# Loading of the causal chunk mask: float32 table staged in SBUF and converted to the uint8 predicate on chip

A Trainium2 kernel in raw Bass, reviewed for correctness before it was run.

## The reference

~~~python
import jax, jax.numpy as jnp
from jax import lax
import numpy as np
D_MODEL = 1024
BATCH = 1
SEQ = 512
DEPTH = 2
EPS = 1e-6
CHUNK = 64
HEAD_DIM = 128
HG_HEADS = D_MODEL // 2 // HEAD_DIM
HG_DK = HEAD_DIM
HG_DV = HEAD_DIM
HG_W = HG_HEADS * HG_DK
RET_HEADS = D_MODEL // 2 // HEAD_DIM
RET_DK = HEAD_DIM
RET_DV = HEAD_DIM
RET_W = RET_HEADS * RET_DK
EVEN_SPLITS = (HG_W, HG_W, HG_HEADS * HG_DV, HG_HEADS * HG_DV,
               RET_W, RET_W, RET_HEADS * RET_DV, RET_HEADS * RET_DV)
EVEN_MIX_W = HG_HEADS * HG_DV + RET_HEADS * RET_DV
GLA_HEADS = 4
GLA_K_W = D_MODEL // 2
GLA_V_W = D_MODEL
GLA_DK = GLA_K_W // GLA_HEADS
GLA_DV = GLA_V_W // GLA_HEADS
GLA_RANK = 16
GLA_GATE_NORM = 16.0
ODD_SPLITS = (GLA_K_W, GLA_K_W, GLA_V_W, GLA_V_W, GLA_RANK)
N_EXPERTS = 16
N_GROUPS = 4
EXPERTS_PER_GROUP = N_EXPERTS // N_GROUPS
TOP_K = 2
D_EXPERT = D_MODEL // 2
ROPE_BASE = 10000.0
N_EVEN = (DEPTH + 1) // 2
N_ODD = DEPTH // 2
kernel_name = "hybrid_hgrn2_retnet_gla_grouped_moe_adaln"
def split_cols(a, sizes):
    offs = np.cumsum(sizes)[:-1]
    return jnp.split(a, [int(o) for o in offs], axis=-1)
def rmsnorm(x, w):
    xf = x.astype(jnp.float32)
    y = xf * lax.rsqrt(jnp.mean(xf * xf, axis=-1, keepdims=True) + EPS) * w.astype(jnp.float32)
    return y.astype(x.dtype)
def head_rmsnorm(o, w, n_heads):
    B_, S, W = o.shape
    oh = o.reshape(B_, S, n_heads, W // n_heads)
    oh = oh * lax.rsqrt(jnp.mean(oh * oh, axis=-1, keepdims=True) + EPS)
    return oh.reshape(B_, S, W) * w.astype(jnp.float32)
def to_heads(a, n_heads):
    B_, S, W = a.shape
    return a.reshape(B_, S, n_heads, W // n_heads).transpose(0, 2, 1, 3)
def from_heads(o):
    B_, H, S, d = o.shape
    return o.transpose(0, 2, 1, 3).reshape(B_, S, H * d)
def rotary(x):
    S, dh = x.shape[2], x.shape[3]
    inv = ROPE_BASE ** (-jnp.arange(0, dh, 2, dtype=jnp.float32) / dh)
    ang = jnp.arange(S, dtype=jnp.float32)[:, None] * inv[None, :]
    cos, sin = jnp.cos(ang), jnp.sin(ang)
    x1, x2 = x[..., : dh // 2], x[..., dh // 2:]
    return jnp.concatenate([x1 * cos - x2 * sin, x2 * cos + x1 * sin], axis=-1)
def chunk_gated_linear_attention(q, k, v, log_g):
    f32 = jnp.float32
    B_, H, S, dk = q.shape
    dv = v.shape[-1]
    n = S // CHUNK
    q = q.astype(f32).reshape(B_, H, n, CHUNK, dk)
    k = k.astype(f32).reshape(B_, H, n, CHUNK, dk)
    v = v.astype(f32).reshape(B_, H, n, CHUNK, dv)
    lg = log_g.astype(f32)
    lg = lg.reshape(lg.shape[0], H, n, CHUNK, lg.shape[-1])
    b = jnp.cumsum(lg, axis=3)
    b_last = b[:, :, :, CHUNK - 1:, :]
    b_mid = b[:, :, :, CHUNK // 2 - 1: CHUNK // 2, :]
    causal = jnp.tril(jnp.ones((CHUNK, CHUNK), dtype=bool))
    scores = jnp.einsum('bhntk,bhnsk->bhnts', q * jnp.exp(b - b_mid), k * jnp.exp(b_mid - b))
    o_intra = jnp.einsum('bhnts,bhnsv->bhntv', jnp.where(causal, scores, 0.0), v)
    q_inter = q * jnp.exp(b)
    u = jnp.einsum('bhnsk,bhnsv->bhnkv', k * jnp.exp(b_last - b), v)
    decay = jnp.exp(b_last[:, :, :, 0, :])
    def step(state, inp):
        q_c, u_c, d_c = inp
        o_c = jnp.einsum('bhtk,bhkv->bhtv', q_c, state)
        return d_c[..., None] * state + u_c, o_c
    state0 = jnp.zeros((B_, H, dk, dv), f32)
    _, o_inter = lax.scan(step, state0, (jnp.moveaxis(q_inter, 2, 0),
                                          jnp.moveaxis(u, 2, 0),
                                          jnp.moveaxis(decay, 2, 0)))
    o = o_intra + jnp.moveaxis(o_inter, 0, 2)
    return o.reshape(B_, H, S, dv)
def even_mixer(h, w_in, lb, hg_norm_w, ret_norm_w, w_out):
    f32 = jnp.float32
    S = h.shape[1]
    proj = h @ w_in
    hq, hf, hi, hg, rq, rk, rv, rg = split_cols(proj, EVEN_SPLITS)
    f = lb + (1.0 - lb) * jax.nn.sigmoid(hf.astype(f32))
    o_hg = chunk_gated_linear_attention(
        to_heads(jax.nn.sigmoid(hq.astype(f32)), HG_HEADS),
        to_heads(1.0 - f, HG_HEADS),
        to_heads(hi, HG_HEADS),
        to_heads(jnp.log(f), HG_HEADS))
    o_hg = head_rmsnorm(from_heads(o_hg), hg_norm_w, HG_HEADS) * jax.nn.silu(hg.astype(f32))
    log_gamma = jnp.log1p(-jnp.exp2(-5.0 - jnp.arange(RET_HEADS, dtype=f32)))
    log_g = jnp.broadcast_to(log_gamma[None, :, None, None], (1, RET_HEADS, S, 1))
    q_r = rotary(to_heads(rq.astype(f32), RET_HEADS))
    k_r = rotary(to_heads(rk.astype(f32), RET_HEADS)) * (RET_DK ** -0.5)
    o_ret = chunk_gated_linear_attention(q_r, k_r, to_heads(rv, RET_HEADS), log_g)
    o_ret = head_rmsnorm(from_heads(o_ret), ret_norm_w, RET_HEADS) * jax.nn.silu(rg.astype(f32))
    o = jnp.concatenate([o_hg, o_ret], axis=-1).astype(h.dtype)
    return o @ w_out
def odd_mixer(h, w_in, w_a2, b_a2, gla_norm_w, w_out):
    f32 = jnp.float32
    proj = h @ w_in
    gq, gk, gv, gg, ga = split_cols(proj, ODD_SPLITS)
    log_a = jax.nn.log_sigmoid((ga @ w_a2 + b_a2).astype(f32)) / GLA_GATE_NORM
    o = chunk_gated_linear_attention(
        to_heads(gq.astype(f32) * (GLA_DK ** -0.5), GLA_HEADS),
        to_heads(gk, GLA_HEADS),
        to_heads(gv, GLA_HEADS),
        to_heads(log_a, GLA_HEADS))
    o = head_rmsnorm(from_heads(o), gla_norm_w, GLA_HEADS) * jax.nn.silu(gg.astype(f32))
    return o.astype(h.dtype) @ w_out
def grouped_moe(h, w_router, b_router, w_gate, w_up, w_down):
    f32 = jnp.float32
    B_, S, D = h.shape
    t = h.reshape(-1, D)
    probs = jax.nn.softmax((t @ w_router).astype(f32), axis=-1)
    sel = probs + b_router.astype(f32)
    group_score = sel.reshape(-1, N_GROUPS, EXPERTS_PER_GROUP).max(axis=-1)
    group_mask = jax.nn.one_hot(jnp.argmax(group_score, axis=-1), N_GROUPS, dtype=bool)
    expert_mask = jnp.repeat(group_mask, EXPERTS_PER_GROUP, axis=-1)
    _, top_i = lax.top_k(jnp.where(expert_mask, sel, -jnp.inf), TOP_K)
    top_w = jnp.take_along_axis(probs, top_i, axis=-1)
    top_w = top_w / jnp.sum(top_w, axis=-1, keepdims=True)
    combine = jnp.sum(jax.nn.one_hot(top_i, N_EXPERTS, dtype=f32) * top_w[..., None], axis=1)
    def expert(acc, inp):
        wg, wu, wd, cw = inp
        y = (jax.nn.silu(t @ wg) * (t @ wu)) @ wd
        return acc + cw[:, None] * y.astype(f32), None
    out, _ = lax.scan(expert, jnp.zeros(t.shape, f32), (w_gate, w_up, w_down, combine.T))
    return out.astype(h.dtype).reshape(B_, S, D)
def setup_inputs(seed: int = 0) -> dict:
    key = jax.random.key(seed)
    ks = jax.random.split(key, 24)
    nrm = jax.random.normal
    D = D_MODEL
    return {
        "x": nrm(ks[0], (BATCH, SEQ, D), jnp.float32),
        "c": nrm(ks[1], (BATCH, D), jnp.float32),
        "w_ada": nrm(ks[2], (DEPTH, D, 6 * D), jnp.float32) * (0.5 * D ** -0.5),
        "b_ada": nrm(ks[3], (DEPTH, 6 * D), jnp.float32) * 0.02,
        "norm_mix_w": 1.0 + 0.05 * nrm(ks[4], (DEPTH, D), jnp.float32),
        "norm_ffn_w": 1.0 + 0.05 * nrm(ks[5], (DEPTH, D), jnp.float32),
        "w_in_even": nrm(ks[6], (N_EVEN, D, sum(EVEN_SPLITS)), jnp.float32) * D ** -0.5,
        "hg_lb_logits": 0.1 * nrm(ks[7], (DEPTH + 1, HG_W), jnp.float32),
        "hg_norm_w": 1.0 + 0.05 * nrm(ks[8], (N_EVEN, HG_HEADS * HG_DV), jnp.float32),
        "ret_norm_w": 1.0 + 0.05 * nrm(ks[9], (N_EVEN, RET_HEADS * RET_DV), jnp.float32),
        "w_out_even": nrm(ks[10], (N_EVEN, EVEN_MIX_W, D), jnp.float32) * EVEN_MIX_W ** -0.5,
        "w_in_odd": nrm(ks[11], (N_ODD, D, sum(ODD_SPLITS)), jnp.float32) * D ** -0.5,
        "w_gla_a2": nrm(ks[12], (N_ODD, GLA_RANK, GLA_K_W), jnp.float32) * GLA_RANK ** -0.5,
        "b_gla_a2": 0.02 * nrm(ks[13], (N_ODD, GLA_K_W), jnp.float32),
        "gla_norm_w": 1.0 + 0.05 * nrm(ks[14], (N_ODD, GLA_V_W), jnp.float32),
        "w_out_odd": nrm(ks[15], (N_ODD, GLA_V_W, D), jnp.float32) * GLA_V_W ** -0.5,
        "w_router": nrm(ks[16], (D, N_EXPERTS), jnp.float32) * D ** -0.5,
        "b_router": 0.01 * nrm(ks[17], (N_EXPERTS,), jnp.float32),
        "w_gate": nrm(ks[18], (DEPTH, N_EXPERTS, D, D_EXPERT), jnp.float32) * D ** -0.5,
        "w_up": nrm(ks[19], (DEPTH, N_EXPERTS, D, D_EXPERT), jnp.float32) * D ** -0.5,
        "w_down": nrm(ks[20], (DEPTH, N_EXPERTS, D_EXPERT, D), jnp.float32) * D_EXPERT ** -0.5,
        "final_norm_w": 1.0 + 0.05 * nrm(ks[21], (D,), jnp.float32),
    }
def reference(x, c, w_ada, b_ada, norm_mix_w, norm_ffn_w, w_in_even, hg_lb_logits,
              hg_norm_w, ret_norm_w, w_out_even, w_in_odd, w_gla_a2, b_gla_a2,
              gla_norm_w, w_out_odd, w_router, b_router, w_gate, w_up, w_down,
              final_norm_w):
    lb_table = jnp.cumsum(jax.nn.softmax(hg_lb_logits.astype(jnp.float32), axis=0), axis=0)
    c_act = jax.nn.silu(c)
    for l in range(DEPTH):
        mod = c_act @ w_ada[l] + b_ada[l]
        sh1, sc1, g1, sh2, sc2, g2 = jnp.split(mod[:, None, :], 6, axis=-1)
        h = rmsnorm(x, norm_mix_w[l]) * (1.0 + sc1) + sh1
        j = l // 2
        if l % 2 == 0:
            y = even_mixer(h, w_in_even[j], lb_table[l], hg_norm_w[j], ret_norm_w[j], w_out_even[j])
        else:
            y = odd_mixer(h, w_in_odd[j], w_gla_a2[j], b_gla_a2[j], gla_norm_w[j], w_out_odd[j])
        x = x + g1 * y
        h = rmsnorm(x, norm_ffn_w[l]) * (1.0 + sc2) + sh2
        x = x + g2 * grouped_moe(h, w_router, b_router, w_gate[l], w_up[l], w_down[l])
    return rmsnorm(x, final_norm_w)
_drawn_inputs = setup_inputs
def setup_inputs(seed=0):
    import zlib
    import numpy as np
    out = dict(_drawn_inputs(seed))
    spreads = {}
    factors = {'hg_lb_logits': 25.04, 'b_gla_a2': 8.0, 'gla_norm_w': 2.93}
    for name, (base, spread) in spreads.items():
        noise = np.random.default_rng([zlib.crc32(name.encode()), seed]).standard_normal(out[name].shape)
        drawn = base * np.exp(spread * noise) if base else spread * noise
        out[name] = __import__('jax').numpy.asarray(drawn.astype(out[name].dtype))
    for name, factor in factors.items():
        out[name] = (out[name] * factor).astype(out[name].dtype)
    return out
~~~

## The kernel before

This version passed the check below.

Parts that the change does not touch are left out, as marked.

~~~python
from contextlib import ExitStack
import numpy as np
import concourse.bass as bass
from concourse import mybir
F32 = mybir.dt.float32
U32 = mybir.dt.uint32
U8 = mybir.dt.uint8
ALU = mybir.AluOpType
ACT = mybir.ActivationFunctionType
AX = mybir.AxisListType.X
P = 128
D = 1024
S = 512
DEPTH = 2
EPS = 1e-6
NT = S // P
KD = D // P
CHUNK = 64
NCH = S // CHUNK
HEADS = 4
E = 16
GROUPS = 4
EPG = E // GROUPS
DE = D // 2
KE = DE // P
UNIT = 8 * 512
NADA = 6 * D // 512
MAXOVER = 8
NLIST = E + MAXOVER + 2
GLA_RANK = 16
BIG = 100.0
CONST_WIDTHS = [("ident", 128), ("ones", 128), ("tri", 128), ("scanmask", 512), ("cos", 512), ("sin", 512),
                ("gamrow", 4 * 128), ("decay", 4 * 128), ("kdecay", 4), ("tokid", 4), ("iota_e", 16),
                ("iota_e_big", 16), ("iota_g_big", 4), ("iota_j", 8), ("eps", 1)]
CONST_AT = {}
NCONST = 0
for _name, _w in CONST_WIDTHS:
    CONST_AT[_name] = (NCONST, NCONST + _w)
    NCONST += _w
def gamma_powers():
    f32 = np.float32
    lg = np.log1p(-np.exp2(f32(-5.0) - np.arange(HEADS, dtype=f32))).astype(f32)
    return lg.astype(np.float64)
def constants():
    f32 = np.float32
    c = np.zeros((P, NCONST), f32)
    def put(name, v):
        a, b = CONST_AT[name]
        c[:, a:b] = v
    p = np.arange(P)
    t = np.arange(S)
    put("ident", np.eye(P))
    put("ones", 1.0)
    put("tri", (p[:, None] < p[None, :]))
    put("scanmask", (t % CHUNK != 0)[None, :])
    half = P // 2
    inv = f32(10000.0) ** (-np.arange(0, P, 2, dtype=f32) / f32(P))
    ang = (np.arange(S, dtype=f32)[:, None] * inv[None, :].astype(f32)).astype(f32)
    put("cos", np.cos(ang).T[p % half])
    put("sin", np.sin(ang).T[p % half] * np.where(p < half, -1.0, 1.0)[:, None])
    lg = gamma_powers()
    scale = float(P) ** -0.5
    put("gamrow", np.concatenate([np.exp(lg[h] * (p + 1)) for h in range(HEADS)])[None, :])
    dist = p[None, :] - p[:, None]
    put("decay", np.concatenate([np.where(dist >= 0, np.exp(lg[h] * dist) * scale, 0.0) for h in range(HEADS)], 1))
    put("kdecay", np.stack([np.exp(lg[h] * (P - 1 - p)) * scale for h in range(HEADS)], 1))
    put("tokid", p[:, None] + P * np.arange(NT)[None, :])
    put("iota_e", np.arange(E)[None, :])
    put("iota_e_big", np.arange(E)[None, :] + BIG)
    put("iota_g_big", np.arange(GROUPS)[None, :] + BIG)
    put("iota_j", np.arange(MAXOVER)[None, :])
    put("eps", EPS)
    s = p[:, None]
    tt = p[None, :]
    m = ((s // CHUNK == tt // CHUNK) & (s <= tt)).astype(np.uint8)
    return c, np.tile(m, (1, NT))
def schedule():
    phases = []
    st = [("ada", a) if k == 0 else ("adacol", a) for a in range(4) for k in range(2)]
    st.append(("norm", 0))
    nxt = [4]
    def adas(count):
        out = []
        first = nxt[0]
        pend = [a for a in range(first - 2, first) if a >= 4]
        out += [("adacol", a) for a in pend]
        out += [("ada", a) for a in range(first, first + count)]
        nxt[0] += count
        return out
    ret = [(s_, "ret", h) for h in range(HEADS) for s_ in ("prep", "A", "B", "C", "D")]
    hg = [("prep", "hg", 0)]
    for h in range(HEADS):
        hg += [("A", "hg", h)]
        if h + 1 < HEADS:
            hg += [("prep", "hg", h + 1)]
        hg += [("B", "hg", h), ("C", "hg", h), ("D", "hg", h)]
    core = ret + hg
    for kind in ("rq", "rk", "rv"):
        st += [("proj", kind, g) for g in range(4)] + adas(2)
    def take(n):
        out = []
        while n and core:
            out.append(core.pop(0))
            if out[-1][0] != "prep":
                n -= 1
        return out
    for kind, n in (("hf", 1), ("hq", 1), ("hi", 1), ("rg", 2), ("hg", 2)):
        if kind == "rg":
            while core and core[0][1] == "ret":
                st += take(1)
        for g in range(4):
            st.append(("proj", kind, g))
            if kind == "hg":
                continue
            st += take(n)
        if kind == "rg":
            st += take(99)
        st += adas(2)
    st.append(("gb", 0))
    st += [("proj", "wo0", g) for g in range(4)] + adas(2)
    st += [("proj", "wo1", g) for g in range(4)] + adas(2)
    st += [("adacol", a) for a in range(nxt[0] - 2, nxt[0])]
    assert nxt[0] == 2 * NADA, nxt
    phases.append(st)
    st = [("norm", 2), ("low", 0)]
    core = []
    core += [("prep", "gla", 0)]
    for h in range(HEADS):
        core += [("A", "gla", h)]
        if h + 1 < HEADS:
            core += [("prep", "gla", h + 1)]
        core += [("B", "gla", h), ("C", "gla", h), ("D", "gla", h)]
    for kind in ("gq", "gk", "gv0", "gv1"):
        st += [("proj", kind, g) for g in range(4)]
        if kind == "gk":
            st += [core.pop(0)]
    for kind in ("gg0", "gg1"):
        need = 2 if kind == "gg0" else 4
        while any(c[0] != "prep" and c[2] < need for c in core):
            st += [core.pop(0)]
        for g in range(4):
            st.append(("proj", kind, g))
            for _ in range(3):
                if core and kind == "gg0":
                    st.append(core.pop(0))
# ... lines 146 to 160 left out
GATES = {"hg": 0, "rg": 4, "gg0": 0, "gg1": 4}
FILLS = {"ret": [[0, 1, 2]], "hg": [[0, 1, 2, 3, 4, 5, 6]], "gla": [[0, 1, 2, 3], [4, 5, 6]]}
# ... lines 163 to 170 left out
W_COLS = {"hq": 0, "hf": 1, "hi": 2, "hg": 3, "rq": 4, "rk": 5, "rv": 6, "rg": 7,
# ... lines 172 to 196 left out
def trunk(nc, x, c, w_ada, b_ada, norm_mix_w, norm_ffn_w, w_in_even, hg_lb_logits, hg_norm_w, ret_norm_w,
          w_out_even, w_in_odd, w_gla_a2, b_gla_a2, gla_norm_w, w_out_odd, w_router, b_router, w_gate, w_up,
          w_down, final_norm_w, consts, cmask, out):
    phases = number(schedule())
    units = ring_units(schedule())
    gamma = np.exp(gamma_powers() * P)
    with ExitStack() as ctx:
        def sb(name, shape, dt=F32):
            return ctx.enter_context(nc.sbuf_tensor(name, shape, dt))
        def sem(name):
            return ctx.enter_context(nc.semaphore(name))
        def dram(name, shape, dt=F32):
            return nc.dram_tensor(name, shape, dt, kind="Internal").ap()
        ring = sb("ring", [P, 6, UNIT])
        X = sb("X", [P, NT, D])
        HT = sb("HT", [P, KD, S])
        OT = sb("OT", [P, KD, S])
        XN = OT[:, :, :].rearrange("p k s -> p (k s)").rearrange("p (t d) -> p t d", t=NT)
        MX = sb("MX", [P, 6 * 2048])
        SC = ring[:, 4:6, :].rearrange("p a b -> p (a b)")
        C = sb("C", [P, NCONST])
        CM = sb("CM", [P, S], U8)
        VC = sb("VC", [P, 168])
        MOD = sb("MOD", [P, 2 * 48])
        AM = sb("AM", [P, 4, KD])
        WR = sb("WR", [P, KD, E])
        BR = sb("BR", [P, E])
        cact = sb("cact", [P, KD])
        lb = sb("lb", [P, 3, 4])
        lbs = sb("lbs", [P, 4, 4])
        stat = sb("stat", [P, 4, NT])
        smal = sb("smal", [P, 2, 4, NCH])
        PS = ctx.enter_context(nc.psum_tensor("PS", [P, 8, 512], F32))
        def K(name):
            a, b = CONST_AT[name]
            return C[:, a:b]
        ident = K("ident")
        ones = K("ones")
        slot = [ring[:, s, :].rearrange("p (k n) -> p k n", k=8) for s in range(6)]
        slot_down = [ring[:, s, :].rearrange("p (k n) -> p k n", k=KE) for s in range(6)]
        at = [0]
        def sc(n):
            at[0] += n
            assert at[0] <= 2 * UNIT
            return SC[:, at[0] - n:at[0]]
        EB = [sc(512), sc(512)]
        BB = sc(512)
        KTS = sc(512).rearrange("p (i n) -> p i n", i=NT)
        SM = sc(512)
        SQ = sc(1024).rearrange("p (a n) -> p a n", a=2)
        RR = sc(512)
        shared = at[0]
        KB = [sc(512), sc(512)]
        SMR = sc(512)
        STH = sc(1024).rearrange("p (c n) -> p c n", c=8)
        SW = sc(512)
        ACC = [sc(512), sc(512)]
        at[0] = shared
        STG = sc(2048).rearrange("p (c n) -> p c n", c=8)
        at[0] = shared
        rows1 = sc(128)
        rows2 = sc(128)
        def mx(k, n=1):
            return MX[:, k * 512:(k + n) * 512]
        def four(k):
            return MX[:, k * 512:(k + 4) * 512].rearrange("p (h n) -> p h n", h=4)
        FH, QH, VH, QR, KR_, VR = four(0), four(4), four(8), four(12), four(16), four(20)
        QG, KG, LA = four(0), four(4), four(16)
        VG = MX[:, 8 * 512:16 * 512].rearrange("p (t n) -> p t n", t=NT)
        A2 = MX[0:GLA_RANK, 20 * 512:21 * 512]
        GA = MX[0:GLA_RANK, 21 * 512:22 * 512]
        WT = MX[:, 22 * 512:22 * 512 + KD * GLA_RANK].rearrange("p (k n) -> p k n", k=KD)
        GB = mx(0, 2)
        DG = mx(2)
        JUNK = mx(3, 2)
        FW = mx(13, 2)
        G = [mx(5, 2), mx(7, 2)]
        GT = [mx(9, 2).rearrange("p (k n) -> p k n", k=KD), mx(11, 2).rearrange("p (k n) -> p k n", k=KD)]
        SG = mx(13)
        AA = mx(14)
        AT = mx(15).rearrange("p (k n) -> p k n", k=KE)
        Y = [mx(16, 2), mx(18, 2)]
        YG = [[mx(5, 2), mx(7, 2)], [mx(9, 2), mx(11, 2)]]
        RT = MX[:, 20 * 512:24 * 512].rearrange("p (n i e) -> p n i e", n=32, i=NT)
        ZERO = mx(22, 2)
        lists_rows = MX[0:NLIST, 23 * 512:23 * 512 + P]
        small = sb("small", [P, 12, NT])
        slots = sb("slots", [P, 2, NT], U32)
        rowt = sb("rowt", [P, 8, E])
        ctrlf = sb("ctrlf", [P, 1 + NLIST])
        ctrl = sb("ctrl", [P, 1 + NLIST], U32)
        lists = sb("lists", [P, NLIST], U32)
        cur = sb("cur", [P, 2], U32)
        xn_dram = [dram(f"xn_dram{l}", [S, D]) for l in range(DEPTH)]
        y_dram = dram("y_dram", [(E + MAXOVER) * P, D])
        list_dram = [dram(f"list_dram{l}", [NLIST * P, 1]) for l in range(DEPTH)]
        consts_in = sem("consts_in")
        x_in = sem("x_in")
        rows_in = sem("rows_in")
        cols_in = sem("cols_in")
        lists_zeroed = sem("lists_zeroed")
        zero_set = sem("zero_set")
        unit_in = [[sem(f"unit_in{l}_{s}") for s in range(4)] for l in range(DEPTH)]
        tail_in = sem("tail_in")
        fw_in = sem("fw_in")
        out_done = sem("out_done")
        dve_step = sem("dve_step")
        act_step = sem("act_step")
        rowsT = sem("rowsT")
        rows_copied = sem("rows_copied")
        c_ready = sem("c_ready")
        lbmax_ready = sem("lbmax_ready")
        lbexp_ready = sem("lbexp_ready")
        ada_acc = sem("ada_acc")
        ada_col = sem("ada_col")
        ada_stored = sem("ada_stored")
        squares = sem("squares")
        var_ready = sem("var_ready")
        std_ready = sem("std_ready")
        xn_ready = sem("xn_ready")
        hT_psum = sem("hT_psum")
        hT_act = sem("hT_act")
        hT_dve = sem("hT_dve")
        proj_done = sem("proj_done")
        gate_silu = sem("gate_silu")
        taken = [sem("taken0"), sem("taken1")]
        rotated = sem("rotated")
        fin_ready = sem("fin_ready")
        low_done = sem("low_done")
        low_copied = sem("low_copied")
        low_z = sem("low_z")
        low_biased = sem("low_biased")
        low_ln = sem("low_ln")
        f_ready = sem("f_ready")
        lnf_ready = sem("lnf_ready")
        mid_ready = sem("mid_ready")
        exp_ready = sem("exp_ready")
        qk_ready = sem("qk_ready")
        scores_done = sem("scores_done")
        keysT_done = sem("keysT_done")
        masked = sem("masked")
        keys_copied = sem("keys_copied")
        u_done = sem("u_done")
        states_ready = sem("states_ready")
        o_done = sem("o_done")
        o_squared = sem("o_squared")
        o_sum = sem("o_sum")
        o_rstd = sem("o_rstd")
        o_stored = sem("o_stored")
        diag_ready = sem("diag_ready")
        gb_psum = sem("gb_psum")
        gb_ready = sem("gb_ready")
        logits_done = sem("logits_done")
        logits_shifted = sem("logits_shifted")
        logits_exp = sem("logits_exp")
        picks_ready = sem("picks_ready")
# ... lines 353 to 377 left out
        ADA_SRC = [w_ada[a // NADA, :, (a % NADA) * 512:(a % NADA) * 512 + 512].rearrange("(k p) n -> p k n", p=P)
# ... lines 379 to 398 left out
        LAST_CORE = [8, 12]
        EXPERT = [("gateA", w_gate, D, 0, 0), ("upA", w_up, D, 0, 1), ("downA", w_down, DE, 0, 2),
# ... lines 401 to 447 left out
        @block.gpsimd
        def _(pool):
            regs = [pool.alloc_register(f"pool_r{k}") for k in range(6)]
            nc.gpsimd.memset(ZERO, 0.0).then_inc(zero_set, 1)
            pool.wait_ge(zero_set, 1)
            for l in range(DEPTH):
                pool.dma_start(list_dram[l].rearrange("(c p) o -> c (p o)", p=P), lists_rows).then_inc(lists_zeroed, 16)
            for k in range(E, E + MAXOVER):
                pool.dma_start(y_dram[k * P:(k + 1) * P, :], ZERO).then_inc(lists_zeroed, 16)
            for l in range(DEPTH):
                ml = m[l]
                pool.wait_ge(lists_zeroed, 16 * (DEPTH + MAXOVER))
                pool.wait_ge(slots_ready, l + 1)
                tok = K("tokid")
                n = 0
                for i in range(NT):
                    for k in range(2):
                        pool.indirect_dma_start(list_dram[l], bass.IndirectOffsetOnAxis(ap=slots[:, k, i:i + 1], axis=0),
                                                tok[:, i:i + 1], None).then_inc(ids_scattered, 16)
                        n += 1
                pool.wait_ge(ids_scattered, 16 * 8 * (l + 1))
                pool.dma_start(lists_rows, list_dram[l].rearrange("(c p) o -> c (p o)", p=P)).then_inc(lists_in, 16)
                pool.wait_ge(ctrl_ready, l + 1)
                pairs = pool.value_load(ctrl[0:1, 0:1], min_val=E // 2 - 1, max_val=(E + MAXOVER) // 2 - 1) + 1
                pool.wait_ge(lists_ready, l + 1)
                pool.wait_ge(xn_stored, 16 * (l + 1))
                def gather(col, b, done_cur):
                    nc.gpsimd.tensor_copy(cur[:, b:b + 1], lists[:, col]).then_inc(ml["cur_set"], 1)
                    pool.wait_ge(lists_ready, l + 1)
                    pool.wait_ge(ml["cur_set"], done_cur)
                    pool.indirect_dma_start(G[b], None, xn_dram[l],
                                            bass.IndirectOffsetOnAxis(ap=cur[:, b:b + 1], axis=0)
                                            ).then_inc(ml["rows_gatheredA" if b == 0 else "rows_gatheredB"], 16)
                gather(slice(0, 1), 0, 1)
                gather(slice(1, 2), 1, 2)
                with pool.Fori(0, pairs) as i:
                    for b in range(2):
                        r_tr = keep(pool, regs[0], i * 4 + (2 * b + 2))
                        r_cur = keep(pool, regs[1], i * 2 + (b + 3))
                        r_y = keep(pool, regs[2], i * 4 + (2 * b + 2))
                        r_row = keep(pool, regs[3], i * (2 * P) + b * P)
                        r_col = keep(pool, regs[4], i * 2 + (b + 2))
                        pool.wait_ge(lists_ready, l + 1)
                        pool.wait_ge(ml["rowsT_done"], r_tr)
                        gather(bass.ds(r_col, 1), b, r_cur)
                        pool.wait_ge(lists_ready, l + 1)
                        pool.wait_ge(ml["y_ready"], r_y)
                        pool.dma_start(y_dram[bass.ds(r_row, P), :], Y[b]
                                       ).then_inc(ml["y_storedA" if b == 0 else "y_storedB"], 16)
                last = keep(pool, regs[5], pairs * 16)
                more = keep(pool, regs[0], pairs * 16 + 16)
                more4 = keep(pool, regs[1], pairs * 4 + 2)
                pool.wait_ge(slots_ready, l + 1)
                pool.wait_ge(ml["y_storedA"], last)
                pool.wait_ge(ml["y_storedB"], last)
                pool.wait_ge(ml["rows_gatheredA"], more)
                pool.wait_ge(ml["rows_gatheredB"], more)
                pool.wait_ge(ml["rowsT_done"], more4)
                for i in range(NT):
                    if i >= 2:
                        pool.wait_ge(combined, NT * l + i - 1)
                    for k in range(2):
                        pool.indirect_dma_start(YG[i % 2][k], None, y_dram,
                                                bass.IndirectOffsetOnAxis(ap=slots[:, k, i:i + 1], axis=0)
                                                ).then_inc(yg_in[2 * (i % 2) + k], 16)
        @block.scalar
        def _(act):
            me = Chain(act, act_step)
            a = nc.scalar.activation
            act.dma_start(C[:, :], consts).then_inc(consts_in, 16)
            act.dma_start(CM[:, :], cmask).then_inc(consts_in, 16)
            rv = lambda t, w: t.rearrange("a (r w) -> (a r) w", w=w)
            act.dma_start(rows1[0:96, :], rv(b_ada, P)).then_inc(rows_in, 16)
            act.dma_start(rows1[96:112, :], rv(norm_mix_w, P)).then_inc(rows_in, 16)
            act.dma_start(rows1[112:128, :], rv(norm_ffn_w, P)).then_inc(rows_in, 16)
            at_ = 0
            for t in (c, hg_lb_logits, hg_norm_w, ret_norm_w, b_gla_a2, gla_norm_w):
                r = t.shape[0] * t.shape[1] // P
                act.dma_start(rows2[at_:at_ + r, :], rv(t, P)).then_inc(rows_in, 16)
                at_ += r
            act.dma_start(WR[:, :, :], w_router.rearrange("(k p) n -> p k n", p=P)).then_inc(cols_in, 16)
            act.dma_start(BR[:, :], b_router.rearrange("(o n) -> o n", o=1).to_broadcast([P, E])).then_inc(cols_in, 16)
            act.wait_ge(rows_copied, 1)
            a(cact[:, :], VC[:, 128:136], ACT.Silu).then_inc(c_ready, 1)
            act.wait_ge(lbmax_ready, 1)
            a(lb[:, :, :], lb[:, :, :], ACT.Exp).then_inc(lbexp_ready, 1)
            def norm(n):
                if n == 0:
                    act.wait_ge(x_in, 16)
                else:
                    act.wait_ge(x_ready, n)
                for i in range(NT):
                    me.link(a(JUNK, X[:, i, :], ACT.Square, accum_out=stat[:, 0, i:i + 1]))
                a(stat[:, 0, :], stat[:, 0, :], ACT.Copy).then_inc(squares, 1)
                act.wait_ge(var_ready, n + 1)
                a(stat[:, 2, :], stat[:, 1, :], ACT.Sqrt).then_inc(std_ready, 1)
            def to_hT(n, n_ht):
                shift = (n // 2) * 48 + (n % 2) * 24
                for k in range(0, KD, 2):
                    act.wait_ge(hT_psum, KD * n_ht + k + 1)
                    a(HT[:, k, :], PS[:, k % 2, :], ACT.Identity, bias=MOD[:, shift + k:shift + k + 1],
                      scale=AM[:, n, k:k + 1]).then_inc(hT_act, 1)
            def gate_rows(n):
                for half in range(2):
                    act.wait_ge(gb_psum, 2 * n + half + 1)
                    a(GB[:, half * 512:half * 512 + 512], PS[:, 7, :], ACT.Copy).then_inc(gb_ready, 1)
            for l in range(DEPTH):
                for (kind, *arg), n in phases[l]:
                    if kind == "norm":
                        norm(arg[0])
                        to_hT(arg[0], arg[0])
                    elif kind == "low":
                        act.wait_ge(low_done, 1)
                        a(GA, PS[0:GLA_RANK, 7, :], ACT.Copy).then_inc(low_copied, 1)
                        for h in range(HEADS):
                            act.wait_ge(low_biased, h + 1)
                            me.link(a(EB[0], EB[0], ACT.Abs))
                            me.link(a(EB[0], EB[0], ACT.Exp, scale=-1.0))
                            a(EB[0], EB[0], ACT.Ln, bias=1.0).then_inc(low_ln, 1)
                    elif kind == "proj":
                        name, g = arg
                        bank = PS[:, n % 2, :]
                        if name in ("rq", "rk"):
                            dst = QR if name == "rq" else KR_
                            ri = rot_index(name, g)
                            act.wait_ge(proj_done, n + 1)
                            if ri:
                                act.wait_ge(rotated, ri)
                            me.add(a(dst[:, g, :], bank, ACT.Copy))
                            me.add(a(SW[64:128, :], bank[0:64, :], ACT.Copy))
                            a(SW[0:64, :], bank[64:128, :], ACT.Copy).then_inc(taken[n % 2], 1)
                        elif name in ("hf", "hq"):
                            act.wait_ge(proj_done, n + 1)
                            a((FH if name == "hf" else QH)[:, g, :], bank, ACT.Sigmoid).then_inc(taken[n % 2], 1)
                        elif name in GATES:
                            act.wait_ge(proj_done, n + 1)
                            a(bank, bank, ACT.Silu).then_inc(gate_silu, 1)
                        elif name in ("gq", "gk"):
                            act.wait_ge(proj_done, n + 1)
                            a((QG if name == "gq" else KG)[:, g, :], bank, ACT.Copy).then_inc(taken[n % 2], 1)
                    elif kind == "prep":
# ... lines 589 to 595 left out
                        F = FH if what == "hg" else LA
# ... lines 597 to 616 left out
                            a(SQ[:, d, :], PS[:, 6 + d, :], ACT.Square).then_inc(o_squared, 1)
                    elif kind == "D":
                        what, h = arg
                        dv = 256 if what == "gla" else 128
                        act.wait_ge(o_sum, n + 1)
                        me.link(a(RR, PS[:, 2, :], ACT.Ln, bias=K("eps"), scale=1.0 / dv))
                        a(RR, RR, ACT.Exp, scale=-0.5).then_inc(o_rstd, 1)
                    elif kind == "gb":
                        gate_rows(arg[0])
                n_ = 2 * l + 1
                ml = m[l]
                norm(n_)
                act.wait_ge(xn_ready, n_ + 1)
                act.dma_start(xn_dram[l].rearrange("(t p) d -> p t d", p=P), XN).then_inc(xn_stored, 16)
                to_hT(n_, n_)
                act.wait_ge(logits_shifted, l + 1)
                a(RT[:, 0, :, :], RT[:, 0, :, :], ACT.Exp).then_inc(logits_exp, 1)
                gate_rows(n_)
                regs = [act.alloc_register(f"act{l}_r{k}") for k in range(4)]
                act.wait_ge(ctrl_ready, l + 1)
                pairs = act.value_load(ctrl[0:1, 0:1], min_val=E // 2 - 1, max_val=(E + MAXOVER) // 2 - 1) + 1
                shift = l * 48 + 24
                def rows_out(b, v):
                    act.wait_ge(ml["rowsT_done"], v)
                    for k in range(4):
                        ins = a(GT[b][:, k, :], PS[:, 0, k * P:(k + 1) * P], ACT.Identity,
                                bias=MOD[:, shift + k:shift + k + 1], scale=AM[:, n_, k:k + 1])
                    ins.then_inc(ml["gt_act"], 1)
                rows_out(0, 1)
                with act.Fori(0, pairs) as i:
                    i2 = keep(act, regs[0], i * 2)
                    i4 = keep(act, regs[1], i * 4)
                    for b in range(2):
                        act.wait_ge(ml["gate_done"], i2 + (b + 1))
                        act.wait_ge(ml["prod_done"], i4 + 2 * b)
                        a(SG, PS[:, 2, :], ACT.Silu).then_inc(ml["silu_done"], 1)
                        rows_out(1 - b, i4 + (2 * b + 3))
                        for f in range(2):
                            act.wait_ge(ml["prodT_done"], i4 + (2 * b + f + 1))
                            a(AT[:, 2 * f:2 * f + 2, :],
                              PS[:, 5, f * 256:(f + 1) * 256].rearrange("p (k n) -> p k n", k=2),
                              ACT.Copy).then_inc(ml["prodT_copied"], 1)
            norm(4)
            for i in range(NT):
                act.wait_ge(fin_ready, i + 1)
                act.dma_start(out[0, i * P:(i + 1) * P, :], XN[:, i, :]).then_inc(out_done, 16)
            act.wait_ge(out_done, 16 * NT)
        def took(layer, name, g):
            n = next(k for step, k in phases[layer] if step == ("proj", name, g))
            return taken[n % 2], n // 2 + 1
        @block.vector
        def _(dve):
            me = Chain(dve, dve_step)
            v = nc.vector
            tt, ts, stt = v.tensor_tensor, v.tensor_scalar, v.scalar_tensor_tensor
            dve.wait_ge(rowsT, 1)
            v.tensor_copy(VC[:, :], PS[:, 0, 0:168]).then_inc(rows_copied, 1)
            dve.wait_ge(rows_copied, 1)
            L = VC[:, 136:148].rearrange("p (r h) -> p r h", r=3)
            me.link(tt(lbs[:, 0, :], L[:, 0, :], L[:, 1, :], ALU.max))
            me.link(tt(lbs[:, 1, :], lbs[:, 0, :], L[:, 2, :], ALU.max))
            tt(lb[:, :, :], L, lbs[:, 1:2, :].to_broadcast([P, 3, 4]), ALU.subtract).then_inc(lbmax_ready, 1)
            dve.wait_ge(lbexp_ready, 1)
            me.link(tt(lbs[:, 2, :], lb[:, 0, :], lb[:, 1, :], ALU.add))
            me.link(tt(lbs[:, 3, :], lbs[:, 2, :], lb[:, 2, :], ALU.add))
            me.link(v.reciprocal(lbs[:, 2, :], lbs[:, 3, :]))
            me.link(tt(lbs[:, 0, :], lb[:, 0, :], lbs[:, 2, :], ALU.mult))
            me.link(ts(lbs[:, 1, :], lbs[:, 0, :], -1.0, 1.0, ALU.mult, ALU.add))
            dve.wait_ge(c_ready, 1)
            dve.wait_ge(consts_in, 32)
            n_core = 0
            def norm(n):
                dve.wait_ge(squares, n + 1)
                ts(stat[:, 1, :], stat[:, 0, :], 1.0 / D, EPS, ALU.mult, ALU.add).then_inc(var_ready, 1)
                dve.wait_ge(std_ready, n + 1)
                me.link(v.reciprocal(stat[:, 3, :], stat[:, 2, :]))
                if n >= 2:
                    dve.wait_ge(xn_stored, 16 * (n // 2))
                if n == 4:
                    dve.wait_ge(fw_in, 16)
                    for i in range(NT):
                        stt(XN[:, i, :], X[:, i, :], stat[:, 3, i:i + 1], FW, ALU.mult, ALU.mult).then_inc(fin_ready, 1)
                    return
                base = (n // 2) * 48 + (n % 2) * 24
                w = VC[:, 96 + 16 * (n % 2) + KD * (n // 2):][:, 0:KD]
                me.add(stt(AM[:, n, :], MOD[:, base + KD:base + 2 * KD], 1.0, w, ALU.add, ALU.mult))
                for i in range(NT):
                    ins = ts(XN[:, i, :], X[:, i, :], stat[:, 3, i:i + 1], None, ALU.mult)
                    if i < NT - 1:
                        me.add(ins)
                ins.then_inc(xn_ready, 1)
                me.wait()
                for k in range(1, KD, 2):
                    dve.wait_ge(hT_psum, KD * n + k + 1)
                    ts(HT[:, k, :], PS[:, k % 2, :], AM[:, n, k:k + 1], MOD[:, base + k:base + k + 1],
                       ALU.mult, ALU.add).then_inc(hT_dve, 1)
            def gate_diagonals(n):
                gate = (n // 2) * 48 + (n % 2) * 24 + 16
                for half in range(2):
                    if n or half:
                        dve.wait_ge(gb_psum, 2 * n + half)
                    for j in range(4):
                        ins = ts(DG[:, j * P:(j + 1) * P], ident, MOD[:, gate + 4 * half + j:gate + 4 * half + j + 1],
                                 None, ALU.mult)
                        if j < 3:
                            me.add(ins)
                    ins.then_inc(diag_ready, 1)
            def decays(F, K_, Q, h, b, qscale):
                me.link(v.tensor_tensor_scan(BB, K("scanmask"), F[:, h, :], 0.0, ALU.mult, ALU.add))
                B3 = BB.rearrange("p (c n) -> p c n", c=NCH)
                mid = B3[:, :, CHUNK // 2 - 1:CHUNK // 2]
                me.add(v.tensor_copy(smal[:, b, 0, :].unsqueeze(2), mid))
                me.link(v.tensor_copy(smal[:, b, 3, :].unsqueeze(2), B3[:, :, CHUNK - 1:CHUNK]))
                me.add(tt(smal[:, b, 2, :], smal[:, b, 3, :], smal[:, b, 0, :], ALU.subtract))
                tt(F[:, h, :].rearrange("p (c n) -> p c n", c=NCH), B3, mid.to_broadcast([P, NCH, CHUNK]),
                   ALU.subtract).then_inc(mid_ready, 1)
            def decayed(F, K_, Q, b, qscale):
                c3 = lambda t: t.rearrange("p (c n) -> p c n", c=NCH)
                me.add(stt(Q, Q, qscale, EB[b], ALU.mult, ALU.mult))
                me.link(tt(K_, K_, F, ALU.mult))
                me.add(tt(c3(EB[b]), c3(Q), smal[:, b, 1, :].unsqueeze(2).to_broadcast([P, NCH, CHUNK]), ALU.mult))
                tt(c3(F), c3(K_), smal[:, b, 2, :].unsqueeze(2).to_broadcast([P, NCH, CHUNK]),
                   ALU.mult).then_inc(qk_ready, 1)
                me.wait()
            gates_seen = 0
            for l in range(DEPTH):
                me.link(v.memset(SM, 0.0))
                for (kind, *arg), n in phases[l]:
                    if kind == "norm":
                        norm(arg[0])
                    elif kind == "ada":
                        a_ = arg[0]
                        s, val = unit_slot(l, ("ada", a_))
                        dve.wait_ge(unit_in[l][s], val)
                        for k in range(KD):
                            if k == 0:
                                ins = ts(ACC[a_ % 2], slot[s][:, 0, :], cact[:, 0:1], None, ALU.mult)
                            else:
                                ins = stt(ACC[a_ % 2], slot[s][:, k, :], cact[:, k:k + 1], ACC[a_ % 2], ALU.mult, ALU.add)
                            if k < KD - 1:
                                me.link(ins)
# ... lines 758 to 774 left out
                    elif kind == "proj":
                        name, g = arg
                        bank = PS[:, n % 2, :]
                        if name in ("rq", "rk"):
                            Q = (QR if name == "rq" else KR_)[:, g, :]
# ... lines 780 to 808 left out
                    elif kind == "prep":
# ... lines 810 to 818 left out
                        elif what == "hg":
                            F = FH[:, h, :]
# ... lines 821 to 834 left out
                    elif kind == "A":
# ... lines 836 to 841 left out
                        else:
                            v.copy_predicated(SM, CM[:, :], PS[:, 2, :]).then_inc(masked, 1)
                    elif kind == "B":
                        what, h = arg
                        b = n % 2
                        fills = FILLS[what]
                        ST = STG if what == "gla" else STH
# ... lines 849 to 896 left out
                GSC = RT[:, 9, 0, :]
                GEQ = RT[:, 9, 1, :]
                GPN = RT[:, 9, 2, :]
# ... lines 900 to 1004 left out
        def _(pe):
            mm = nc.tensor.matmul
            pe.wait_ge(consts_in, 32)
            pe.wait_ge(rows_in, 16 * 9)
            nc.tensor.transpose(PS[:, 0, 0:128], rows1, ident)
# ... lines 1010 to 1029 left out
            for l in range(DEPTH):
                for (kind, *arg), n in phases[l]:
# ... lines 1032 to 1091 left out
                    elif kind == "B":
# ... lines 1093 to 1101 left out
                        V = {"ret": VR, "hg": VH, "gla": VG}[what]
# ... lines 1103 to 1115 left out
                    elif kind == "C":
# ... lines 1117 to 1123 left out
                        V = {"ret": VR, "hg": VH, "gla": VG}[what]
                        mask = SMR if what == "ret" else SM
                        ST = STG if what == "gla" else STH
                        width = 256 if what == "gla" else 128
                        step_ = P if what == "ret" else CHUNK
                        for d in range(width // P):
                            o_ = PS[:, 6 + d, :]
# ... lines 1131 to 1161 left out
                MM = RT[:, 7, :, :]
# ... lines 1163 to 1233 left out
_INS = ["x", "c", "w_ada", "b_ada", "norm_mix_w", "norm_ffn_w", "w_in_even", "hg_lb_logits", "hg_norm_w",
        "ret_norm_w", "w_out_even", "w_in_odd", "w_gla_a2", "b_gla_a2", "gla_norm_w", "w_out_odd", "w_router",
        "b_router", "w_gate", "w_up", "w_down", "final_norm_w"]
def kernel(**inputs):
# ... lines 1238 to 1242 left out
    for name, a in [(n, inputs[n]) for n in _INS] + [("consts", table), ("cmask", mask)]:
        a = np.ascontiguousarray(a)
        arrays[f"in_{name}"] = a
        args.append(nc.dram_tensor(f"in_{name}", a.shape, mybir.dt.from_np(a.dtype), kind="ExternalInput").ap())
    args.append(nc.dram_tensor("out_0", (1, S, D), F32, kind="ExternalOutput").ap())
# ... lines 1248 to 1251 left out
~~~

## The change

The causal chunk mask is now built on the host as float32 and loaded by DMA into a 512-column staging view, `CMF`, inside the large work buffer `MX`. VectorE then converts it once, before the layer loop, into the resident uint8 tile `CM` that `copy_predicated` reads. The staging view borrows space that the projections fill only later, so it needs no new allocation and the kernel input becomes plain float32.

~~~diff
--- before.py
+++ after.py
@@ -71,9 +71,9 @@
     put("iota_j", np.arange(MAXOVER)[None, :])
     put("eps", EPS)
     s = p[:, None]
     tt = p[None, :]
-    m = ((s // CHUNK == tt // CHUNK) & (s <= tt)).astype(np.uint8)
+    m = ((s // CHUNK == tt // CHUNK) & (s <= tt)).astype(f32)
     return c, np.tile(m, (1, NT))
 def schedule():
     phases = []
     st = [("ada", a) if k == 0 else ("adacol", a) for a in range(4) for k in range(2)]
@@ -278,8 +278,9 @@
         Y = [mx(16, 2), mx(18, 2)]
         YG = [[mx(5, 2), mx(7, 2)], [mx(9, 2), mx(11, 2)]]
         RT = MX[:, 20 * 512:24 * 512].rearrange("p (n i e) -> p n i e", n=32, i=NT)
         ZERO = mx(22, 2)
+        CMF = mx(4)
         lists_rows = MX[0:NLIST, 23 * 512:23 * 512 + P]
         small = sb("small", [P, 12, NT])
         slots = sb("slots", [P, 2, NT], U32)
         rowt = sb("rowt", [P, 8, E])
@@ -514,9 +515,9 @@
         def _(act):
             me = Chain(act, act_step)
             a = nc.scalar.activation
             act.dma_start(C[:, :], consts).then_inc(consts_in, 16)
-            act.dma_start(CM[:, :], cmask).then_inc(consts_in, 16)
+            act.dma_start(CMF, cmask).then_inc(consts_in, 16)
             rv = lambda t, w: t.rearrange("a (r w) -> (a r) w", w=w)
             act.dma_start(rows1[0:96, :], rv(b_ada, P)).then_inc(rows_in, 16)
             act.dma_start(rows1[96:112, :], rv(norm_mix_w, P)).then_inc(rows_in, 16)
             act.dma_start(rows1[112:128, :], rv(norm_ffn_w, P)).then_inc(rows_in, 16)
@@ -683,8 +684,9 @@
             me.link(tt(lbs[:, 0, :], lb[:, 0, :], lbs[:, 2, :], ALU.mult))
             me.link(ts(lbs[:, 1, :], lbs[:, 0, :], -1.0, 1.0, ALU.mult, ALU.add))
             dve.wait_ge(c_ready, 1)
             dve.wait_ge(consts_in, 32)
+            me.link(v.tensor_copy(CM[:, :], CMF))
             n_core = 0
             def norm(n):
                 dve.wait_ge(squares, n + 1)
                 ts(stat[:, 1, :], stat[:, 0, :], 1.0 / D, EPS, ALU.mult, ALU.add).then_inc(var_ready, 1)
~~~

## The check

The check is the build for the chip, then a run in the instruction-level simulator with its race detector on. The run must end, and the outputs must be finite and agree with the reference within bounds. The ways it can end:

A. it passes
B. a data race: two accesses to the same memory (SBUF, PSUM or DRAM) that nothing orders, a PSUM bank conflict among them
C. a semaphore race: a wait that different increments can meet, or an increment or clear that is not ordered with a wait and can change what the wait sees
D. deadlock or hang: instructions wait on each other for ever, whether the build finds the cycle, the simulator stops, or the run times out
E. NaN or inf turns up in an output or on the way
F. wrong values: finite, but they differ from the reference by more than the check allows
G. a read of memory that was never written or still holds another tile's data, or an access out of bounds
H. the build refuses the kernel: no space, an operand or instruction that the hardware rules do not allow, or a check of the builder such as low-precision accumulation
I. the chip stops the program with an error

## The review, before the run

**Staging buffer `CMF` (highest risk).** `CMF = mx(4)` is `MX[:, 2048:2560]`. `MX` is a hand-made overlay, so every view that covers those columns matters.
- `QH` and `KG` are both `four(4)`, columns 2048 to 4095. They are written at the `hq` and `gk` projections, long after start-up.
- `JUNK = mx(3, 2)` is columns 1536 to 2559. Its second half is exactly `CMF`.
- `GB` (0 to 1023), `DG` (1024 to 1535), `ZERO` and `lists_rows` (from 11264) do not touch it.

`JUNK` is the discard output of the norm's squares on ScalarE: `me.link(a(JUNK, X[:, i, :], ACT.Square, accum_out=stat[:, 0, i:i + 1]))`. Its first use is `norm(0)`, near the start of layer 0, after only ada steps. The visible ScalarE branches do nothing for those steps.

**Ordering of the DMA write against `JUNK`.** ScalarE does not wait on `consts_in` itself, but it waits on `rows_copied`. VectorE raises that after `rowsT`, and TensorE starts with `pe.wait_ge(consts_in, 32)`. The mask has therefore landed before ScalarE reaches `norm(0)`, and this pair is ordered.

**Ordering of the VectorE read against `JUNK`.** ScalarE waits, in order, for `rows_copied` 1, `lbmax_ready` 1 and `x_in` 16, then writes `JUNK`.
- VectorE raises `rows_copied` and `lbmax_ready` before `dve.wait_ge(lbexp_ready, 1)`.
- `me.link(v.tensor_copy(CM[:, :], CMF))` comes later: after that wait, five small linked operations, `c_ready` and `consts_in`.
- `lbexp_ready` and `c_ready` run from ScalarE to VectorE, the wrong direction to hold ScalarE back.
- `x_in` is the load of `X`, a dedicated buffer with no earlier user, so that load has no evident reason to wait for VectorE.
- The `me.link` after the copy makes only VectorE wait, on `dve_step`.

No visible edge runs from the copy's completion to the first `Square`. As the Trainium skill's "Trainium Architecture — The Big Picture" says, engines run as independent processors unless a semaphore joins them.

The timing is also close. After its `Exp`, ScalarE can start a 1024-column `Square` as soon as `X` is present. In that same window VectorE runs its five `lbs` operations and then the 512-column copy. If the square's second half lands first, squares of `x` become the mask. Even when the copy wins, the read and the write of columns 2048 to 2559 remain unordered.

One thing could rescue it: the x load could sit behind a wait on VectorE's ada progress in the hidden sync block. Four ada units precede `norm(0)` and layer 0 has four `unit_in` slots, so the first four loads need no slot to be freed. That makes such a wait unlikely.

**Resident mask `CM`.** It is written once on VectorE with a link, and read on VectorE by `v.copy_predicated(SM, CM[:, :], PS[:, 2, :])`. This is safe.

**Semaphore counts.** `consts_in` still gets two increments of 16 against waits of 32. `dve_step` gains one linked step through `Chain`, which issues and waits in one place. No wait can starve.

**Shapes and dtypes.** The host mask is [128, 128] tiled four times to [128, 512], and `CMF` is [128, 512] float32. The DRAM tensor takes its dtype from `mybir.dt.from_np(a.dtype)`, so the DMA does not cast. The conversion of 0.0 and 1.0 to uint8 is exact. Both operands start at partition 0, and the float32 view is 4-byte aligned.

**Uninitialised reads and space.** `dve.wait_ge(consts_in, 32)` precedes the copy, so the source is written. No allocation was added.

**Least trusted place.** `CMF = mx(4)` against `JUNK = mx(3, 2)` in `norm(0)`. Moving the view to columns without an early writer, or making ScalarE wait for the copy before its first `Square`, would close it.

Chances: A 6%, B 86%, C 1%, D 1%, E 1%, F 3%, G 1%, H 1%, I 0%.

Forecast: B

## The result

The version failed with a data race.

~~~text
RaceCondition: Single-core race (core 0)
READ(MX) without proper synchronization with prior op WRITE(MX) which is Activation instruction #17, but this READ is only synchronized with Activation instructions through #15.
Prior Instruction I-870 : ACT Activation wait:S[act_step]>=1 out=[dt.float32@MX_set+1536:[[12288, 128], [1, 1024]], dt.float32@stat_set+1:[[16, 128], [1, 1]]] in=[dt.float32@X_set+1024:[[4096, 128], [1, 1024]], 0, 1, 0] func=ActivationFunctionType.Square  update:S[act_step]++1
Current Instruction I-1460 : DVE TensorCopy wait:S[consts_in]>=32 out=[dt.uint8@CM_set:[[512, 128], [1, 512]]] in=[dt.float32@MX_set+2048:[[12288, 128], [1, 512]]]  update:S[dve_step]++1
~~~

## The repair

A later version passed the same check. Against the failing version:

~~~diff
--- before.py
+++ after.py
@@ -273,19 +273,19 @@
         G = [mx(5, 2), mx(7, 2)]
         GT = [mx(9, 2).rearrange("p (k n) -> p k n", k=KD), mx(11, 2).rearrange("p (k n) -> p k n", k=KD)]
         SG = mx(13)
         AA = mx(14)
         AT = mx(15).rearrange("p (k n) -> p k n", k=KE)
         Y = [mx(16, 2), mx(18, 2)]
         YG = [[mx(5, 2), mx(7, 2)], [mx(9, 2), mx(11, 2)]]
         RT = MX[:, 20 * 512:24 * 512].rearrange("p (n i e) -> p n i e", n=32, i=NT)
         ZERO = mx(22, 2)
-        CMF = mx(4)
+        CMF = mx(5)
         lists_rows = MX[0:NLIST, 23 * 512:23 * 512 + P]
         small = sb("small", [P, 12, NT])
         slots = sb("slots", [P, 2, NT], U32)
         rowt = sb("rowt", [P, 8, E])
         ctrlf = sb("ctrlf", [P, 1 + NLIST])
         ctrl = sb("ctrl", [P, 1 + NLIST], U32)
         lists = sb("lists", [P, NLIST], U32)
         cur = sb("cur", [P, 2], U32)
         xn_dram = [dram(f"xn_dram{l}", [S, D]) for l in range(DEPTH)]
~~~

## Why

**The fault.** The change stages the float32 mask in `CMF = mx(4)`. With `mx(k, n)` giving `MX[:, k * 512:(k + n) * 512]`, that is columns 2048 to 2559. The existing scratch view `JUNK = mx(3, 2)` covers columns 1536 to 2559, so its upper half is exactly `CMF`. ScalarE writes `JUNK` in `norm`, through `me.link(a(JUNK, X[:, i, :], ACT.Square, accum_out=stat[:, 0, i:i + 1]))`.

**The missing order.** Before `norm(0)`, ScalarE waits for `rows_copied` 1, `lbmax_ready` 1 and `x_in` 16. VectorE raises `rows_copied` and `lbmax_ready` before it waits for `lbexp_ready`. The new `me.link(v.tensor_copy(CM[:, :], CMF))` stands after that wait, after five linked `lbs` operations, and after the waits for `c_ready` and `consts_in`. The `me.link` makes VectorE wait on its own `dve_step`, which holds nobody else back.

The first line on which ScalarE does wait for later VectorE work is `act.wait_ge(var_ready, n + 1)`. It stands after all four squares of `norm(0)`, so those four writes are unordered with the copy's read.

**The message.** The read is `MX_set+2048`, 512 wide, which is `CMF`. The write is `MX_set+1536`, 1024 wide, which is `JUNK`. Its accumulator `stat_set+1`, its input `X_set+1024` and `wait:S[act_step]>=1` make it the square of `i = 1` in `norm(0)`.

Counting ScalarE's DMAs and activations but not its waits gives 13 DMAs, then the `Silu` as #14, the `Exp` as #15, and squares #16 and #17. On that count, "only synchronized with Activation instructions through #15" means VectorE's last knowledge of ScalarE is `lbexp_ready`. That numbering is an inference, but it fits exactly.

The square is the prior operation and the copy the current one. The wait on `act_step` also means the square of `i = 0` had already completed. In this run, therefore, the copy came after the mask bytes had been overwritten.

**The repair.** One line changes: `CMF = mx(5)`, columns 2560 to 3071, just past `JUNK`. The squares no longer touch the staging bytes, so the conflict is removed rather than hidden.

Other views still cover those columns: `QH`, `KG`, `G[0]` and `YG[0][0]`. Any ScalarE write to `QH` comes after `norm(0)`, hence after the `var_ready` wait. VectorE raises `var_ready` only after the linked copy has finished. The other three views are filled later still. The run of the repaired version passed.

The host's `astype(f32)`, the DMA into `CMF` and the conversion to uint8 stayed in place. The conversion is the racing read, but its dtypes and its place in the program were left unchanged; only the staging columns moved.

**Not settled.** The shown code does not say when the `X` load lands on a chip, nor what output a run past the race would have given.

## On a chip

Yes, it could do harm: the Trainium skill's "Trainium Architecture — The Big Picture" says engines run in parallel and are ordered only by semaphores, and the code has none between the first squares and the copy. If a square lands first, `CM` is made from squares of `x`, and the hg and gla scores are masked wrongly by `copy_predicated`. Not run on a chip; how often the square would win there is not shown.

## The review in hindsight

The review was right. The deciding step was to expand `CMF = mx(4)` and `JUNK = mx(3, 2)` into columns. It then listed ScalarE's waits before `norm(0)` and noted that `lbexp_ready` and `c_ready` run "the wrong direction to hold ScalarE back".

It left open which side would come first; the message shows the square ahead of the copy. It also left a small doubt about a hidden wait behind the `X` load, and the run settles that nothing there ordered the pair. Its first suggested fix, moving the view to columns without an early writer, is what the repair did.

One step it could have added is the line that ends the unordered window, `act.wait_ge(var_ready, n + 1)`. That line shows that exactly the four squares of `norm(0)` are exposed, and that later ScalarE writers of the same columns come after the copy.

## What to carry to other kernels

When a new view is laid into a hand-made overlay, expand every view to column numbers and look for scratch outputs as well as named data; a discard buffer such as `JUNK` is a real writer. For each overlap, find a semaphore, or a chain of them, that runs from the new reader's completion to the other engine's first write. A wait in the opposite direction, or a link that holds only the reader's own engine, does not order the pair. After moving a view, repeat the check on the new columns: another engine's first write there must stand behind such a wait too.
